# A change to a kernel

A Trainium2 kernel in raw Bass. Each change is traced through the code before it is run; then its result is given, and at the end why.

## The inputs

From the reference program:

~~~python
D_MODEL = 1024
BATCH = 1
SEQ = 512
DEPTH = 1
POOL_WIDTH = D_MODEL // 2
POOL_WINDOWS = (2, 4, 8, 16)
N_POOL_GROUPS = len(POOL_WINDOWS)
POOL_GROUP = POOL_WIDTH // N_POOL_GROUPS
HEAD_DIM = 64
N_HEADS = (D_MODEL // 2) // HEAD_DIM
N_KV = 2
HEADS_PER_KV = N_HEADS // N_KV
Q_WIDTH = N_HEADS * HEAD_DIM
KV_WIDTH = N_KV * HEAD_DIM
CMP_STRIDE = 16
CMP_BLOCK = 2 * CMP_STRIDE
CMP_HIDDEN = 4 * HEAD_DIM
SLC_BLOCK = 64
N_SELECT = 16
WINDOW = 512
Q_BLOCK = SLC_BLOCK
ALIBI_MAX = 8.0
MIX_SIZES = (POOL_WIDTH, Q_WIDTH, KV_WIDTH, KV_WIDTH, KV_WIDTH, KV_WIDTH, KV_WIDTH, KV_WIDTH, 3 * N_HEADS, 2 * D_MODEL)
MIX_IN = sum(MIX_SIZES)
V_SLOTS = (3, 5, 7)
D_FF = 2816
ALPHA = (2.0 * DEPTH) ** 0.25
BETA = (8.0 * DEPTH) ** -0.25
LN_EPS = 1e-5
NEG = -1e30
FORCE = 1e9
kernel_name = 'hybrid_pool_nsa_macaron_block'
~~~

The reference program's inputs, by name, type and shape:

~~~text
x: float32 [1, 512, 1024]
c: float32 [1, 1024]
ln_in_g: float32 [1024]
ln_in_b: float32 [1024]
w_ada: float32 [1, 1024, 9216]
b_ada: float32 [1, 9216]
ffn1_w_in: float32 [1, 1024, 5632]
ffn1_w_out: float32 [1, 2816, 1024]
ln1_g: float32 [1, 1024]
ln1_b: float32 [1, 1024]
w_mix_in: float32 [1, 1024, 3864]
pool_w: float32 [1, 4, 128, 128]
pool_scale: float32 [1, 512]
cmp_pos_k: float32 [1, 32, 64]
cmp_k_w1: float32 [1, 2048, 256]
cmp_k_w2: float32 [1, 256, 64]
cmp_pos_v: float32 [1, 32, 64]
cmp_v_w1: float32 [1, 2048, 256]
cmp_v_w2: float32 [1, 256, 64]
w_branch_a: float32 [1, 512, 1024]
w_branch_b: float32 [1, 512, 1024]
w_mix_out: float32 [1, 1024, 1024]
ln2_g: float32 [1, 1024]
ln2_b: float32 [1, 1024]
ffn2_w_in: float32 [1, 1024, 5632]
ffn2_w_out: float32 [1, 2816, 1024]
ln3_g: float32 [1, 1024]
ln3_b: float32 [1, 1024]
~~~

## The kernel

This version passes the check below. Parts that the changes do not touch are left out, as marked.

~~~python
import math
from contextlib import ExitStack
import numpy as np
import concourse.bass as bass
from concourse import mybir
F32 = mybir.dt.float32
F32R = mybir.dt.float32r
ALU = mybir.AluOpType
ACT = mybir.ActivationFunctionType
AX = mybir.AxisListType
P = 128
D = 1024
T = 512
KT = D // P
TT = T // P
F = 2816
FT = F // P
HEADS, HEAD = 8, 64
# ... lines 19 to 21 left out
N_CMP = T // STRIDE - 1
# ... lines 23 to 27 left out
EPS = 1e-5
# ... lines 29 to 36 left out
MIX_BANK = {n: i if i < 8 else i % 2 for i, n in enumerate(MIX8)}
B_FFN1 = 0
B_MIX = B_FFN1 + IN_PANELS + OUT_PANELS
# ... lines 40 to 52 left out
TURN_BANK = [4, 5, 7]
PT_T = 3 * P
PT_LEN = 13 * P
O_BANK = 6
FIRST = 6
HALF = T // 2
GROUP = 4
LATE = {1: [7], 2: [5, 6, 7]}
# ... lines 61 to 70 stand in the diff
FIRST_LOADS = [("p", 0), ("a", 0), ("a", 1), ("p", 1), ("a", 2), ("a", 3), ("p", 2), ("a", 4), ("a", 5), ("p", 3),
               ("a", 6), ("a", 7), ("p", 4), ("p", 5), ("p", 6)]
FIRST_SPLITS = [[1], [2], [3], [4], [], [5], [6], []]
AHEAD = 2
TOKEN_ACT = [1, 3]
LAST_ACT = [0, 2, 4, 6]
SBUF_BASE = 16512
O_X = SBUF_BASE
O_HHI = O_X + 4 * KT * T
O_HLO = O_HHI + 4 * KT * T
# ... lines 81 to 83 left out
O_ADARAW = O_WLO + 4 * 4096
O_ACC = O_ADARAW + 3 * 2048
O_SCR = O_ACC + 3 * 4096
# ... lines 87 to 94 left out
def part(h):
    return slice(HALF * h, HALF * h + HALF)
def low_ready(L, h, k):
    if k in LOW_DVE[h]:
        return "dve", len(LOW_DVE[0] + LOW_DVE[1]) * (L - 1) + len(LOW_DVE[0]) * h + LOW_DVE[h].index(k) + 1
# ... lines 100 to 103 left out
def build(nc, xT, cols, ada_w, ada1, ffn_in, ffn_out, mix_w, pool_w, branch_w, mixout_w,
          w1, w2, pos, ident_in, dist_in, cbias_in, cmask_in, icnt_in, out):
    with ExitStack() as ctx:
# ... lines 107 to 109 left out
        X = at("X", [P, KT, T], O_X)
        h_hi = at("h_hi", [P, KT, T], O_HHI, F32R)
        h_lo = at("h_lo", [P, KT, T], O_HLO, F32R)
# ... lines 113 to 117 left out
        scr = at("scr", [P, 4, T], O_SCR)
        hh = at("hh", [P, KT, T], O_ADARAW)
# ... lines 120 to 161 left out
        ident = at("ident", [P, P], o)
# ... lines 163 to 166 left out
        mod = at("mod", [P, 6, 8], o + 2432)
# ... lines 168 to 172 left out
        st = at("st", [P, 8, TT], o + 4352)
# ... lines 174 to 176 left out
        psum = ctx.enter_context(nc.psum_tensor("psum", [P, 8, T], F32))
# ... lines 178 to 201 left out
        s_added = sem("s_added")
        q_added = sem("q_added")
# ... lines 204 to 229 left out
        var_done = sem("var_done")
        std_done = sem("std_done")
# ... lines 232 to 235 left out
        h_hi_done = sem("h_hi_done")
        h_split = sem("h_split")
        half_made = sem("half_made")
        z_half = sem("z_half")
        sum_half = sem("sum_half")
        sq_half = sem("sq_half")
        q_half = sem("q_half")
        h_low_dve = sem("h_low_dve")
        h_low_pool = sem("h_low_pool")
        x_scaled = sem("x_scaled")
# ... lines 246 to 307 left out
        def _(sp):
            def panel(p, src, width=1024, slot=None):
                need(sp, split_done, p - 1)
                sp.dma_start(raw[:, slot, 0:width], src).then_inc(raw_landed[slot], 16)
# ... lines 312 to 317 left out
            def feed_forward(n):
# ... lines 319 to 329 left out
                if n == 2:
                    for p in range(GROUP):
                        need(sp, split_done, base + p - 1)
                        for i in range(2):
                            q, left = 6 * (2 * p + i), GROUP
                            while left:
                                w = min(left, 8 - q % 8)
                                to = (GROUP * (i + 1) - left) * P
# ... lines 338 to 368 left out
            for i in range(4):
                sp.dma_start(X[:, 2 * i:2 * i + 2, :], xT[:, 2 * i:2 * i + 2, :]).then_inc(
# ... lines 371 to 396 left out
            def branch_panel(i):
                m, j = divmod(i, 3)
                if m < KT:
                    src = branch_w[m, :, :] if j == 2 else mix_w[k8 + 2 * m + j, :, :]
# ... lines 401 to 413 left out
            for m in range(KT):
# ... lines 415 to 418 left out
                sp.dma_start(out[m, :, :], X[:, m, :]).then_inc(out_stored, 16)
            sp.wait_ge(out_stored, 16 * KT)
        @block.gpsimd
        def _(gp):
# ... lines 423 to 425 left out
            gp.memset(inv[:, 2:4], 1.0 / D).then_inc(memset_done, 1)
            def split(p, slot):
                gp.wait_ge(split_hi, p + 1)
                gp.tensor_tensor(w_lo[:, slot, :], raw[:, slot % 2, :], w_hi[:, slot, :].bitcast(F32),
                                 ALU.subtract).then_inc(split_done, 1)
# ... lines 431 to 458 left out
            def low(L, h, m):
                gp.wait_ge(h_hi_done, 8 + 16 * (L - 1) + 8 * h + m + 1)
                gp.tensor_tensor(h_lo[:, m, part(h)], hh[:, m, part(h)], h_hi[:, m, part(h)].bitcast(F32),
                                 ALU.subtract).then_inc(h_low_pool, 1)
# ... lines 463 to 490 left out
        def _(pe):
# ... lines 492 to 528 left out
            def first_norm():
                for m in range(KT):
# ... lines 531 to 533 left out
                    pe.matmul(psum[q:q + 32, 0, :], ones[:, 0:32], X[:, m, :], start=(m < 2), stop=(m >= 6))
# ... lines 535 to 545 left out
            def first_norm_row(i):
                pe.wait_ge(stats_small, i + 1)
                for t in range(TT):
                    ins = pe.matmul(psum[:, 2 + i, t * P:(t + 1) * P], st[:, (0, 5)[i], t:t + 1].broadcast_to([P, P]),
                                    ident[:, :], start=True, stop=True)
                ins.then_inc(rows_ready, 1)
            def last_norm():
                def columns(col, src):
                    for t in range(TT):
                        ins = pe.matmul(psum[:, 6, col + 2 * t:col + 2 * t + 2], src[:, t * P:(t + 1) * P], inv[:, 2:4],
                                        start=True, stop=True)
                    return ins
                def turn(t, tiles):
                    for m in tiles:
                        ins = pe.transpose(psum[:, 2 * t + m // 4, (m % 4) * P:(m % 4) * P + P],
                                           X[:, m, t * P:(t + 1) * P], ident[:, :])
                    return ins
                pe.wait_ge(s_added, S0[3] + 6)
                columns(0, scr[:, 0, :])
                pe.wait_ge(z_done, Z0[3] + 8)
                for b in (5, 7):
# ... lines 567 to 573 stand in the diff
                        if half == 0 and t == 3:
                            pe.wait_ge(var_done, 6)
                        turn(t, range(4 * half, 4 * half + 4)).then_inc(tokens_turned, 1)
                for m in range(KT):
                    half = m // 4
                    if m % 4 == 0:
                        pe.wait_ge(tokens_act, 2 * half + 2)
                        pe.wait_ge(tokens_dve, 2 * half + 2)
                    for t in range(TT):
                        ins = pe.transpose(psum[:, 2 * (m % 4) + half, t * P:(t + 1) * P],
                                           tokens[:, t, m * P:(m + 1) * P], ident[:, :])
                    ins.then_inc(turned_back, 1)
            def turned_sums(L, h):
                late = len(LATE[L])
                for i, added in enumerate((sum_half, q_half)):
                    pe.wait_ge(added, ZH0[L] + late * (h + 1))
                    for t in range(2):
                        to = HALF * i + P * t
                        ins = pe.transpose(psum[:, SUM_BANK, to:to + P], scr[:, i, HALF * h + P * t:HALF * h + P * t + P],
                                           ident[:, :])
                ins.then_inc(stats_ready, 1)
            def rows(L, h):
                pe.wait_ge(stats_small, 2 * L + h + 1)
                for i in range(2):
# ... lines 598 to 604 stand in the diff
                    turned_sums(L, h)
                if step == ROWS_AT[h]:
                    rows(L, h)
            def group(L):
                p0 = (B_MIX, B_FFN2)[L - 1]
                for h in range(2):
                    for k in range(KT):
# ... lines 612 to 616 left out
                        if h == 0 and k % 2 == 0:
                            pe.wait_ge(split_done, p0 + k // 2 + 1)
                        for m in range(GROUP):
                            ins = product(psum[:, GROUP_BANK[L][m], part(h)], k // 2, GROUP * (k % 2) + m,
                                          h_hi[:, k, part(h)], h_lo[:, k, part(h)], k == 0, k == KT - 1)
# ... lines 622 to 625 left out
            def feed_forward(n):
# ... lines 627 to 632 left out
                if n == 1:
                    for i in range(FIRST * KT):
# ... lines 635 to 647 left out
                        ins = product(bank(m), (i // 8) % 4, i % 8, h_hi[:, k, :], h_lo[:, k, :], k == 0, k == KT - 1)
# ... lines 649 to 920 left out
            for m in range(LATE[2][0]):
# ... lines 922 to 930 left out
                    ins = product(bank(m % 2), p % 4, k, mixed_hi[:, k, :], mixed_lo[:, k, :],
                                  k == 0, k == KT - 1)
                ins.then_inc(panels_used, 1)
            pe.wait_ge(ada_taken, 6)
            for h in range(2):
                for i, m in enumerate(LATE[2]):
                    p = B_MIXOUT + m
# ... lines 938 to 944 stand in the diff
                        ins = product(psum[:, (m + h) % 2, part(h)], p % 4, k, mixed_hi[:, k, part(h)],
                                      mixed_lo[:, k, part(h)], k == 0, k == KT - 1)
                        if k == KT - 1:
                            ins.then_inc(panels_used if h else half_made, 1)
                        if h == 1:
                            beside(2, 0, KT * i + k)
            feed_forward(2)
        @block.scalar
        def _(act):
            chain = [0]
            def link(ins):
                chain[0] += 1
                ins.then_inc(act_chain, 1)
                act.wait_ge(act_chain, chain[0])
            def split(p, slot, filled):
                act.wait_ge(raw_landed[slot % 2], 16 * filled)
                need(act, panels_used, p - 3)
                act.activation(w_hi[:, slot, :], raw[:, slot % 2, :], ACT.Copy).then_inc(split_hi, 1)
            todo = [0]
            def split_before(used):
                while todo[0] < min(used + 3, N_PANELS):
                    p = todo[0]
                    split(p, p % 4, loads_of(p))
                    todo[0] += 1
            def wait_used(used):
                split_before(used)
                act.wait_ge(panels_used, used)
# ... lines 972 to 978 stand in the diff
                act.activation(arow[:, k, :], psum[:, 6 + k % 2, 0:2 * P],
                               ACT.Copy).then_inc(first_rows_taken, 1)
            def norm():
                act.wait_ge(var_done, 1)
                act.activation(st[:, 4, :], st[:, 3, :], ACT.Sqrt).then_inc(std_done, 1)
                first_row(0)
                def make_h(m):
                    act.wait_ge(xhat_done, m + 1)
                    act.wait_ge(first_mod, m + 1)
                    act.activation(hbuf[:, m, :], X[:, m, :], ACT.Identity,
                                   bias=mod[:, 1, m:m + 1], scale=mod[:, 0, m:m + 1]).then_inc(h_made, 1)
                def make_hi(m):
                    act.wait_ge(h_made, m)
                    act.activation(h_hi[:, m, :], hbuf[:, m, :], ACT.Copy).then_inc(h_hi_done, 1)
                act.wait_ge(scaled, 1)
                act.activation(scr[:, 2, :], bank(2), ACT.Copy).then_inc(rows_copied, 1)
                act.wait_ge(xhat_done, 1)
                act.wait_ge(first_mod, 1)
                act.activation(h_hi[:, 0, :], X[:, 0, :], ACT.Identity,
                               bias=mod[:, 1, 0:1], scale=mod[:, 0, 0:1]).then_inc(h_hi_done, 1)
                act.activation(scr[:, 3, :], bank(3), ACT.Copy).then_inc(rows_copied, 1)
# ... lines 1000 to 1012 left out
                    scale_x(0, m)
            def scale_x(L, m):
                act.wait_ge(xhat_done, (8, 24, 40)[L] if L else m + 1)
                act.activation(X[:, m, :], X[:, m, :], ACT.Identity,
                               bias=mod[:, 3, m:m + 1], scale=mod[:, 2, m:m + 1]).then_inc(x_scaled, 1)
            def square_half(L, i, h):
# ... lines 1019 to 1051 stand in the diff
                if L == 2:
                    square_half(2, 1, 1)
                make(0, 1)
                make(0, 2)
                square_half(L, late - 1, 1)
                make(0, 3)
                make(0, 4)
                split_before(p0 + 1)
# ... lines 1060 to 1071 left out
                for m in range(1, KT):
                    make(1, m)
                split_before(p0 + 2)
                for m in range(4):
                    scale_x(L, m)
                split_before(p0 + 3)
                for m in range(4, KT):
# ... lines 1079 to 1085 stand in the diff
                act.wait_ge(var_done, 6)
                act.activation(st[:, 4, :], st[:, 3, :], ACT.Sqrt).then_inc(std_done, 1)
                act.wait_ge(shift_made, 1)
                for half in range(2):
                    for t in TOKEN_ACT:
                        act.wait_ge(tokens_turned, 4 * half + t + 1)
                        act.activation(tokens[:, t, 512 * half:512 * half + 512], bank(2 * t + half), ACT.Identity,
                                       bias=st[:, 7, t:t + 1], scale=st[:, 5, t:t + 1]).then_inc(tokens_act, 1)
                act.wait_ge(mod_ready, 4)
                for m in LAST_ACT:
                    act.wait_ge(turned_back, m + 1)
                    act.activation(X[:, m, :], bank(2 * (m % 4) + m // 4), ACT.Identity,
                                   bias=mod[:, 3, m:m + 1], scale=mod[:, 2, m:m + 1]).then_inc(last_act, 1)
            def feed_forward(n):
                base, cb = in_base(n), chunk_base(n)
                def chunk(it, c2, b=None):
                    c = 2 * it + c2
                    if not (isinstance(c, int) and c == 0):
                        act.wait_ge(hidden_made, cb + c)
                        act.activation(act_hi[:, c - 1, :] if isinstance(c, int) else
                                       act_hi[:, bass.ds(c - 1, 1), :].rearrange("p o t -> p (o t)"),
                                       scr[:, 1 - c2, :], ACT.Copy).then_inc(act_hi_done, 1)
# ... lines 1108 to 1111 left out
                    act.activation(scr[:, c2, :], bank(2 * c2 if b is None else b), ACT.Tanh,
# ... lines 1113 to 1115 left out
                if n == 1:
                    split_before(base + 5)
                    act.wait_ge(panels_used, base + FIRST)
                    for c in range(FIRST // 2):
                        chunk(c // 2, c % 2, 2 * c)
                        if c == 0:
                            split_before(base + 6)
                else:
                    split_before(base + 4)
                    act.wait_ge(panels_used, base + GROUP)
                    chunk(0, 0, 2)
                    split_before(base + 5)
                    chunk(0, 1, 4)
                    split_before(base + 6)
# ... lines 1130 to 1141 left out
                act.activation(act_hi[:, FT - 1, :], scr[:, (FT - 1) % 2, :], ACT.Copy).then_inc(act_hi_done, 1)
            act.dma_start(colv[:, :], cols[:, :]).then_inc(cols_landed, 16)
            act.dma_start(ident[:, :], ident_in[:, :]).then_inc(ident_landed, 16)
            act.wait_ge(cols_landed, 16)
            act.activation(cact[:, :], colv[:, C_C:C_C + 8], ACT.Tanh, scale=0.5).then_inc(c_tanh, 1)
            for m in range(0, KT, 2):
                act.wait_ge(x_landed[m // 2], 16)
                act.activation(hbuf[:, m, :], X[:, m, :], ACT.Square).then_inc(sq_done, 1)
# ... lines 1150 to 1161 left out
            def take_u(g):
                act.activation(pads[:, g % 2, 16:528], bank(2 + g), ACT.Copy).then_inc(act_evac, 1)
            def pool_high(g):
                act.wait_ge(pool_delta, g + 2)
                act.activation(pool_hi[:, g, :], pads[:, 2 + g % 2, 16:528], ACT.Copy).then_inc(pool_hi_done, 1)
            def take_q(j):
                wait_used(taken(f"q{j}"))
                act.activation(qT[:, j, :], bank(MIX_BANK[f"q{j}"]), ACT.Copy, scale=HEAD ** -0.5).then_inc(act_evac, 1)
# ... lines 1170 to 1188 left out
            act.activation(sq, hb, ACT.Square).then_inc(cmp_sq, 1)
# ... lines 1190 to 1196 left out
            for br, name in enumerate(("kslc", "kwin")):
                wait_used(taken(name))
                act.activation(kT[:, br, :], bank(MIX_BANK[name]), ACT.Copy).then_inc(act_evac, 1)
# ... lines 1200 to 1206 left out
            def take_turned(u, i):
# ... lines 1208 to 1213 left out
                src = bank(TURN_BANK[i % 3], w * len(heads)).rearrange("p (h c) -> p h c", c=w)
                act.activation(dst, src, ACT.Copy).then_inc(turned_act, 1)
            def take_heads(j):
                act.wait_ge(o_made, 2 * j + 2)
                act.activation(o_hi[:, j, :], bank(O_BANK), ACT.Copy).then_inc(o_hi_done, 1)
            for t in range(TT):
                exps(0, t)
            for v, name in enumerate(("vslc", "vwin")):
                wait_used(taken(name))
                act.activation(vT[:, v, :], bank(MIX_BANK[name]), ACT.Copy).then_inc(act_evac, 1)
# ... lines 1224 to 1227 left out
            for s in range(1, NPU + 1):
# ... lines 1229 to 1238 left out
                if s in (4, 6):
                    split_before(B_BRANCH + s // 2 - 2)
                if s < NPU:
                    exps(s, 3)
            for m in range(KT):
# ... lines 1244 to 1252 left out
                act.activation(mixed_hi[:, m, :], tab[:, m % 2, 0, :], ACT.Copy).then_inc(br_hi, 1)
            act.preload_act_table(ACT.Sqrt)
            for m in range(LATE[2][0]):
                split_before(B_MIXOUT + m + 1)
                square(2, m)
            split_before(B_FFN2 - 2)
            norm_halves(2)
            feed_forward(2)
            act.preload_act_table(ACT.Sqrt)
            for m in range(KT):
                split_before(B_FFN2 + IN_PANELS + 3 * m + 3)
# ... lines 1264 to 1267 left out
        def _(dve):
            chain = [0]
            def link(ins):
                chain[0] += 1
                ins.then_inc(dve_chain, 1)
                dve.wait_ge(dve_chain, chain[0])
            def sums(L, m):
                if m == 0 or m == KT - 1:
                    return
                if m > 1:
                    dve.wait_ge(s_added, S0[L] + m - 1)
                dve.wait_ge(z_done, Z0[L] + m + 1)
                a = X[:, 0, :] if m == 1 else scr[:, 0, :]
                dve.tensor_tensor(scr[:, 0, :], a, X[:, m, :], ALU.add).then_inc(s_added, 1)
# ... lines 1282 to 1288 stand in the diff
                for i in range(2):
                    ins = dve.tensor_reduce(colp[:, 4 * i:4 * i + 4],
                                            bank(b + i).rearrange("p (m c) -> p m c", c=P), AX.X, ALU.add)
                link(ins)
                dve.tensor_tensor(ada[:, 8 * chunk:8 * chunk + 8], colp[:, 0:8],
                                  colv[:, C_BADA + 8 * chunk:C_BADA + 8 * chunk + 8],
                                  ALU.add).then_inc(ada_taken, 1)
            def norm_columns(L):
                g = colv[:, C_LNG + 8 * L:C_LNG + 8 * L + 8]
                b = colv[:, C_LNB + 8 * L:C_LNB + 8 * L + 8]
                if L < 3:
                    sh = ada[:, 24 * L:24 * L + 8]
                    sc = ada[:, 24 * L + 8:24 * L + 16]
                    link(dve.tensor_scalar(mod[:, 5, :], sc, 1.0, None, ALU.add))
                    dve.scalar_tensor_tensor(mod[:, 0, :], mod[:, 5, :], -0.5, g, ALU.mult, ALU.mult)
                    link(dve.tensor_tensor(mod[:, 1, :], mod[:, 5, :], b, ALU.mult))
                    dve.tensor_scalar(mod[:, 2, :], g, -0.5 * ALPHA, None, ALU.mult)
                    dve.tensor_scalar(mod[:, 3, :], b, ALPHA, None, ALU.mult)
                    dve.tensor_tensor(mod[:, 1, :], mod[:, 1, :], sh, ALU.add).then_inc(mod_ready, 1)
                else:
                    dve.tensor_scalar(mod[:, 2, :], g, -0.5, None, ALU.mult)
                    dve.tensor_scalar(mod[:, 3, :], b, 1.0, None, ALU.mult).then_inc(mod_ready, 1)
            def norm(L):
                if L == 0:
                    dve.wait_ge(x_stats, 1)
                    dve.tensor_copy(st[:, 0:2, :].rearrange("p i t -> p t i"),
                                    psum[:, 1, 0:2 * TT].rearrange("p (t i) -> p t i", i=2)).then_inc(stats_small, 1)
                    dve.wait_ge(stats_small, 1)
                    link(dve.tensor_tensor(st[:, 2, :], st[:, 0, :], st[:, 0, :], ALU.mult))
                else:
                    dve.wait_ge(last_turned, 2)
                    link(dve.tensor_reduce(st[:, 1, :], bank(7).rearrange("p (t c) -> p t c", c=P), AX.X, ALU.add))
                    dve.wait_ge(stats_ready, 5)
                    dve.scalar_tensor_tensor(st[:, 0, :], st[:, 1, :], 1.0 / D, psum[:, 6, 0:2 * TT:2], ALU.mult,
                                             ALU.add).then_inc(stats_small, 1)
                    dve.wait_ge(sq_done, Q0[3] + 8)
                    link(dve.tensor_reduce(st[:, 6, :], scr[:, 3, :].rearrange("p (t c) -> p t c", c=P), AX.X, ALU.add))
                    link(dve.scalar_tensor_tensor(st[:, 1, :], st[:, 6, :], 1.0 / D, psum[:, 6, 2 * TT:4 * TT:2],
                                                  ALU.mult, ALU.add))
                    dve.wait_ge(mean_squared, 1)
                link(dve.tensor_tensor(st[:, 3, :], st[:, 1, :], st[:, 2, :], ALU.subtract))
                dve.tensor_scalar(st[:, 3, :], st[:, 3, :], 0.0, EPS, ALU.max, ALU.add).then_inc(var_done, 1)
                dve.wait_ge(std_done, 6 if L else 1)
                link(dve.reciprocal(st[:, 5, :], st[:, 4, :]))
                link(dve.tensor_tensor(st[:, 6, :], st[:, 5, :], st[:, 5, :], ALU.mult))
                link(dve.tensor_tensor(st[:, 6, :], st[:, 6, :], st[:, 3, :], ALU.mult))
                if L == 0:
                    link(dve.tensor_scalar(st[:, 6, :], st[:, 6, :], -0.5, 1.5, ALU.mult, ALU.add))
                    dve.tensor_tensor(st[:, 5, :], st[:, 5, :], st[:, 6, :], ALU.mult).then_inc(stats_small, 1)
# ... lines 1338 to 1388 stand in the diff
                b = ROW_BANK[L][h]
                dve.wait_ge(rows_ready, 2 * L + h + 1)
                dve.tensor_tensor(X[:, m, part(h)], X[:, m, part(h)], psum[:, b, 0:HALF], ALU.subtract).then_inc(scaled, 1)
                dve.wait_ge(scaled, n)
                dve.tensor_tensor(X[:, m, part(h)], X[:, m, part(h)], psum[:, b, HALF:], ALU.mult).then_inc(xhat_done, 1)
# ... lines 1394 to 1407 stand in the diff
                    late_tile(2, 1, 0)
                    late_sum(2, 1, 0)
                    late_square(2, 0, 0)
                    late_square(2, 1, 0)
                late_tile(L, last, 0)
                late_sum(L, last, 0)
                late_square(L, last, 0)
# ... lines 1415 to 1449 left out
            def last_tokens():
                dve.wait_ge(stats_small, 2 * 3 + 2)
                dve.scalar_tensor_tensor(st[:, 7, :], st[:, 0, :], -1.0, st[:, 5, :], ALU.mult,
# ... lines 1453 to 1460 left out
                for m in range(KT):
                    if m not in LAST_ACT:
                        dve.wait_ge(turned_back, m + 1)
                        dve.tensor_scalar(X[:, m, :], bank(2 * (m % 4) + m // 4), mod[:, 2, m:m + 1],
                                          mod[:, 3, m:m + 1], ALU.mult, ALU.add).then_inc(last_dve, 1)
            def ada_unit(phase, step, q):
# ... lines 1467 to 1475 left out
                else:
                    dve.wait_ge(ada_used, u - N_ADA[phase] + 1)
                    dve.scalar_tensor_tensor(a, ada_raw[:, q % 3, :], sc, a, ALU.mult, ALU.add).then_inc(ada_used, 1)
            def feed_forward(n):
                base, cb = in_base(n), chunk_base(n)
                def lo(c, b):
# ... lines 1482 to 1487 left out
                    dve.tensor_tensor(lo_, scr[:, b, :], hi.bitcast(F32), ALU.subtract).then_inc(act_split, 1)
                def chunk(it, c2, with_ada, b=None):
# ... lines 1490 to 1494 left out
                    dve.scalar_tensor_tensor(scr[:, c2, :], scr[:, c2, :], 1.0, bank(b0),
                                             ALU.add, ALU.mult).then_inc(gated, 1)
# ... lines 1497 to 1504 left out
                    dve.tensor_tensor(scr[:, c2, :], scr[:, c2, :], bank(b0 + 1), ALU.mult).then_inc(hidden_made, 1)
# ... lines 1506 to 1519 left out
            def residual(L, gate_chunk, factor, used):
# ... lines 1521 to 1524 left out
                for m in range(tiles):
# ... lines 1526 to 1534 left out
                    if m == 3:
                        dve.wait_ge(ada_taken, cols0 + chunks)
                        dve.wait_ge(x_scaled, 8 * L)
                        norm_columns(L)
                    dve.wait_ge(panels_used, used(m))
                    dve.wait_ge(x_scaled, 8 * (L - 1) + m + 1)
                    dve.scalar_tensor_tensor(X[:, m, :], bank(y_bank + m % 2), mod[:, 4, m:m + 1], X[:, m, :],
                                             ALU.mult, ALU.add).then_inc(z_done, 1)
# ... lines 1543 to 1547 left out
            for q in range(4):
                dve.memset(pick[32 * q:32 * q + 1, q // 2:q // 2 + 1], 1.0 / D).then_inc(pick_made, 1)
# ... lines 1550 to 1557 left out
            dve.tensor_scalar(mod[:, 3, :], b0, ALPHA, None, ALU.mult).then_inc(mod_ready, 1)
            for m in range(1, KT, 2):
                dve.wait_ge(x_landed[m // 2], 16)
                dve.tensor_tensor(hbuf[:, m, :], X[:, m, :], X[:, m, :], ALU.mult).then_inc(x_squared, 1)
            dve.wait_ge(x_summed, 1)
            dve.tensor_copy(sqsum[:, :], bank(0)).then_inc(x_sums_taken, 1)
            def first_columns(k):
# ... lines 1565 to 1570 left out
                dve.scalar_tensor_tensor(mod[:, 1, k:k + 1], shift_, colv[:, C_BADA + k:C_BADA + k + 1],
                                         mod[:, 5, k:k + 1], ALU.add, ALU.add).then_inc(first_mod, 1)
            def first_low(L, k):
                dve.wait_ge(h_hi_done, 8 * L + k + 1)
                dve.tensor_tensor(h_lo[:, k, :], hbuf[:, k, :], h_hi[:, k, :].bitcast(F32),
                                  ALU.subtract).then_inc(h_split, 1)
            def first_tile(m):
# ... lines 1578 to 1581 left out
                dve.tensor_tensor(X[:, m, :], X[:, m, :], scr[:, 2, :] if m else bank(2),
                                  ALU.subtract).then_inc(scaled, 1)
# ... lines 1584 to 1616 left out
            for kv, name in enumerate(("kc", "vc")):
                dve.wait_ge(panels_used, B_MIX + GROUP)
                for half in range(2):
                    for r in range(2):
                        for g in range(GROUPS):
                            src = psum[64 * g:64 * g + 64, kv, r:T:2].rearrange("p (n i) -> p i n", i=8)
# ... lines 1623 to 1629 left out
            for g, w in enumerate(WINDOWS):
# ... lines 1631 to 1647 left out
                dve.tensor_tensor(s[:, 16:32], head, u[:, 16:32], ALU.subtract).then_inc(pool_delta, 1)
                if g >= 1:
                    dve.wait_ge(pool_hi_done, g)
                    dve.tensor_tensor(pool_lo[:, g - 1, :], pads[:, 2 + (g - 1) % 2, 16:528],
                                      pool_hi[:, g - 1, :].bitcast(F32), ALU.subtract).then_inc(pool_split, 1)
            dve.wait_ge(pool_hi_done, 4)
            dve.tensor_tensor(pool_lo[:, 3, :], pads[:, 3, 16:528],
                              pool_hi[:, 3, :].bitcast(F32), ALU.subtract).then_inc(pool_split, 1)
# ... lines 1656 to 1662 left out
            dve.scalar_tensor_tensor(scr[:, 0, 0:256], sq, 1.0, hb, ALU.add, ALU.mult).then_inc(cmp_act, 1)
# ... lines 1664 to 1676 left out
            dve.tensor_scalar(G[:, :, :], gt, 0.5, 0.5, ALU.mult, ALU.add).then_inc(gates_taken, 1)
            Pv = Pc[:, :, :, 0:N_CMP]
            dve.wait_ge(mixc_landed, 16 * 5)
            for t in range(TT):
                dve.wait_ge(cmp_scored, t // 2 + 1)
                col = (t % 2) * HEADS * N_CMP
                src = psum[:, 6 + t // 2, col:col + HEADS * N_CMP].rearrange("p (j g n) -> p g j n", g=2, n=N_CMP)
# ... lines 1684 to 1690 left out
            dve.tensor_tensor(Pm, Pm, over_blocks(cst[:, 0, :]), ALU.subtract).then_inc(cmp_shifted, 1)
# ... lines 1692 to 1712 left out
            def scales(u, part):
                j, br = PAIR_UNITS[u]
                ts = slice(0, 3) if part == 0 else slice(3, 4)
# ... lines 1716 to 1719 left out
                dve.tensor_tensor(pscl[:, cs].rearrange("p (t h) -> p t h", h=2),
                                  pscl[:, cs].rearrange("p (t h) -> p t h", h=2),
                                  G[:, ts, c:c + 3 * HPG + 1:3 * HPG], ALU.mult).then_inc(scales_made, 1)
# ... lines 1723 to 1728 left out
            def take_turned(u, i):
# ... lines 1730 to 1735 left out
                src = bank(TURN_BANK[i % 3], w * len(heads)).rearrange("p (h c) -> p h c", c=w)
                dve.tensor_copy(dst, src).then_inc(turned_dve, 1)
            def take_heads(j):
                dve.wait_ge(o_hi_done, j + 1)
                dve.tensor_tensor(o_lo[:, j, :], bank(O_BANK), o_hi[:, j, :].bitcast(F32),
                                  ALU.subtract).then_inc(o_split, 1)
# ... lines 1742 to 1748 left out
            for g in range(4):
                dve.wait_ge(poolout_hi, g + 1)
                dve.scalar_tensor_tensor(pool_lo[:, g, :], bank(4 + g), colv[:, C_PSCALE + g:C_PSCALE + g + 1],
                                         pool_hi[:, g, :].bitcast(F32), ALU.mult, ALU.subtract).then_inc(poolout_split, 1)
# ... lines 1753 to 1774 left out
            def mixed_lo_part(m):
                dve.wait_ge(br_hi, m + 1)
                dve.tensor_tensor(mixed_lo[:, m, :], tab[:, m % 2, 0, :], mixed_hi[:, m, :].bitcast(F32),
                                  ALU.subtract).then_inc(br_split, 1)
            for m in range(KT):
# ... lines 1780 to 1783 left out
                for q in range(2):
                    dve.wait_ge(br_tanh, 2 * m + q + 1)
                    dve.scalar_tensor_tensor(tab[:, m % 2, q, :], tab[:, m % 2, q, :], 1.0, bank(b + 2 + q),
                                             ALU.add, ALU.mult).then_inc(br_gated, 1)
                dve.wait_ge(br_gated, 2 * m + 2)
                dve.tensor_tensor(tab[:, m % 2, 0, :], tab[:, m % 2, 0, :], tab[:, m % 2, 1, :],
                                  ALU.add).then_inc(br_mixed, 1)
# ... lines 1791 to 1874 left out
~~~

## The check

Each version is built for the chip and then run in the instruction-level simulator with its race detector on. The run must end, and the outputs must be finite and agree with the reference within bounds. A version can fail by a data race, a semaphore race, a deadlock, NaN or inf, wrong values, a read of memory that it has not written, or a refusal by the build. The simulator fills memory that was never written with NaN and refuses most reads of bytes that still belong to an earlier tile. The race detector takes semaphore waits and drains, with what follows from them, as order. Queue order serves between TensorE's matmuls and transposes, except in the row-tile case below; on another engine it does not order a compute instruction's write after an earlier compute instruction's read, whatever the distance. It also counts as data races, when nothing orders them, two engines on one PSUM bank and 32-partition quadrant, reads included; two matmuls from different row tiles of one tiling mode into one bank and quadrant; and two Pool instructions in which different Q7 cores both read or both write the same 16 partitions, the cores being counted from each operand's start partition. A wait on an engine's compute instruction covers its earlier compute instructions. Most reads of SBUF or PSUM bytes last written under another tensor's name are refused, padding included.

## Change 1, to the kernel above

~~~diff
--- before.py
+++ after.py
@@ -61,10 +61,12 @@
 GROUP_BANK = {1: [0, 1, 2, 3], 2: [2, 3, 4, 5]}
 SUM_BANK = 6
 ROW_BANK = {1: [7, 5], 2: [7, 1]}
+LOW_BANK = {1: 4, 2: 0}
 SUMS_AT, ROWS_AT = (4, 1), (13, 5)
 Z0 = {1: 0, 2: 7, 3: 12}
 ZH0 = {1: 0, 2: 2}
-S0 = {1: 0, 2: 6, 3: 10}
+S0 = {1: 0, 2: 7, 3: 14}
+QA0 = {1: 0, 2: 6, 3: 10}
 Q0 = {1: 4, 2: 11, 3: 16}
 LOW_DVE = [[0, 5], [0]]
 LOW_POOL = [[k for k in range(KT) if k not in LOW_DVE[h]] for h in range(2)]
@@ -567,7 +569,7 @@
                     for t in range(TT):
                         ins = pe.transpose(psum[:, b, t * P:(t + 1) * P], X[:, KT - 1, t * P:(t + 1) * P], ident[:, :])
                     ins.then_inc(last_turned, 1)
-                pe.wait_ge(q_added, S0[3] + 6)
+                pe.wait_ge(q_added, QA0[3] + 6)
                 columns(2 * TT, scr[:, 1, :]).then_inc(stats_ready, 1)
                 for half in range(2):
                     for t in range(TT):
@@ -598,7 +600,7 @@
                     for t in range(2):
                         to = HALF * i + P * t
                         ins = pe.transpose(psum[:, ROW_BANK[L][h], to:to + P],
-                                           st[:, (7, 5)[i], 2 * h + t:2 * h + t + 1].broadcast_to([P, P]), ident[:, :])
+                                           st[:, (7, 6)[i], 2 * h + t:2 * h + t + 1].broadcast_to([P, P]), ident[:, :])
                 ins.then_inc(rows_ready, 1)
             def beside(L, h, step):
                 if step == SUMS_AT[h]:
@@ -938,7 +940,7 @@
                     if h == 0 and i < 2:
                         pe.wait_ge(z_done, Z0[2] + m - 1)
                     else:
-                        pe.wait_ge(z_half, ZH0[2] + 3 * h + i - 1)
+                        pe.wait_ge(sum_half, ZH0[2] + 3 * h + i - 1)
                     if h == 0:
                         pe.wait_ge(split_done, p + 1)
                     for k in range(KT):
@@ -972,7 +974,7 @@
             def square(L, m):
                 act.wait_ge(z_done, Z0[L] + m + 1)
                 if m >= 2:
-                    act.wait_ge(q_added, S0[L] + max(m - 2, 1))
+                    act.wait_ge(q_added, QA0[L] + max(m - 2, 1))
                 act.activation(scr[:, 2 + m % 2, :], X[:, m, :], ACT.Square).then_inc(sq_done, 1)
             def first_row(k):
                 act.wait_ge(first_rows, k + 1)
@@ -1019,33 +1021,34 @@
                 m = LATE[L][i]
                 n = ZH0[L] + len(LATE[L]) * h + i
                 act.wait_ge(z_half, n + 1)
-                if i >= 2:
-                    act.wait_ge(q_half, n - 1)
-                else:
-                    act.wait_ge(q_added, S0[L] + m - 2)
-                act.activation(scr[:, 2 + m % 2, part(h)], X[:, m, part(h)], ACT.Square).then_inc(sq_half, 1)
+                if m < KT - 1:
+                    act.wait_ge(q_added, QA0[L] + m - 2)
+                to = psum[:, ROW_BANK[L][h], 0:HALF] if m == KT - 1 else scr[:, 2 + m % 2, part(h)]
+                act.activation(to, X[:, m, part(h)], ACT.Square).then_inc(sq_half, 1)
             def norm_halves(L):
                 p0 = (B_MIX, B_FFN2)[L - 1]
                 late = len(LATE[L])
                 def root(h):
                     act.wait_ge(var_done, 2 * L + h)
-                    act.activation(st[:, 4, 2 * h:2 * h + 2], st[:, 3, 2 * h:2 * h + 2], ACT.Sqrt).then_inc(std_done, 1)
+                    act.activation(psum[:, ROW_BANK[L][h], 10:12], psum[:, ROW_BANK[L][h], 8:10],
+                                   ACT.Sqrt).then_inc(std_done, 1)
                 def make_first(h):
                     act.wait_ge(xhat_done, 8 + 16 * (L - 1) + 8 * h + 1)
                     act.activation(h_hi[:, 0, part(h)], X[:, 0, part(h)], ACT.Identity,
                                    bias=mod[:, 1, 0:1], scale=mod[:, 0, 0:1]).then_inc(h_hi_done, 1)
                 def make(h, m):
                     act.wait_ge(xhat_done, 8 + 16 * (L - 1) + 8 * h + m + 1)
-                    act.activation(hh[:, m, part(h)], X[:, m, part(h)], ACT.Identity,
+                    to = psum[:, LOW_BANK[L], 0:HALF] if m in LOW_DVE[h] else hh[:, m, part(h)]
+                    act.activation(to, X[:, m, part(h)], ACT.Identity,
                                    bias=mod[:, 1, m:m + 1], scale=mod[:, 0, m:m + 1]).then_inc(h_made, 1)
                     act.wait_ge(h_made, 7 + 14 * (L - 1) + 7 * h + m)
-                    act.activation(h_hi[:, m, part(h)], hh[:, m, part(h)], ACT.Copy).then_inc(h_hi_done, 1)
+                    act.activation(h_hi[:, m, part(h)], to, ACT.Copy).then_inc(h_hi_done, 1)
                 for i in range(late):
                     square_half(L, i, 0)
-                split_before(p0 - 1)
                 root(0)
                 if L == 2:
                     square_half(2, 0, 1)
+                split_before(p0 - 1)
                 split_before(p0)
                 act.wait_ge(mod_ready, L + 1)
                 make_first(0)
@@ -1079,7 +1082,7 @@
                     scale_x(L, m)
             def last_norm():
                 act.wait_ge(last_turned, 1)
-                act.wait_ge(q_added, S0[3] + 6)
+                act.wait_ge(q_added, QA0[3] + 6)
                 act.activation(scr[:, 3, :], bank(5), ACT.Square).then_inc(sq_done, 1)
                 act.wait_ge(stats_small, 2 * 3 + 1)
                 act.activation(st[:, 2, :], st[:, 0, :], ACT.Square).then_inc(mean_squared, 1)
@@ -1282,7 +1285,7 @@
             def squares(L, m):
                 dve.wait_ge(sq_done, Q0[L] + m + 1)
                 if m > 1:
-                    dve.wait_ge(q_added, S0[L] + m - 1)
+                    dve.wait_ge(q_added, QA0[L] + m - 1)
                 a = scr[:, 2, :] if m == 1 else scr[:, 1, :]
                 dve.tensor_tensor(scr[:, 1, :], a, scr[:, 2 + m % 2, :], ALU.add).then_inc(q_added, 1)
             def modulation(b, chunk):
@@ -1338,51 +1341,60 @@
                 else:
                     dve.scalar_tensor_tensor(st[:, 5, :], st[:, 6, :], 3.0, st[:, 5, :], ALU.subtract,
                                              ALU.mult).then_inc(stats_small, 1)
+            def late_bank(L, i, h):
+                return 5 - h if L == 1 else (LATE[L][i] + h) % 2
+            def late_parts(L):
+                for i, m in enumerate(LATE[L]):
+                    dve.wait_ge(x_scaled, 8 * (L - 1) + m + 1)
+                    dve.wait_ge(s_added, S0[L] + LATE[L][0] - 1 + i)
+                    dve.tensor_tensor(scr[:, 0, :], scr[:, 0, :], X[:, m, :], ALU.add).then_inc(s_added, 1)
             def late_tile(L, i, h):
                 late = LATE[L]
                 m = late[i]
-                b = 5 - h if L == 1 else (m + h) % 2
                 if h == 0:
                     dve.wait_ge(half_made, (0, 0, 1)[L] + i + 1)
                 else:
                     dve.wait_ge(panels_used, (0, B_MIX, B_FFN2)[L] - len(late) + i + 1)
-                dve.wait_ge(x_scaled, 8 * (L - 1) + m + 1)
-                dve.scalar_tensor_tensor(X[:, m, part(h)], psum[:, b, part(h)], mod[:, 4, m:m + 1], X[:, m, part(h)],
-                                         ALU.mult, ALU.add).then_inc(z_half, 1)
+                if h == 0 and i == 0:
+                    dve.wait_ge(s_added, S0[L] + 7)
+                dve.scalar_tensor_tensor(X[:, m, part(h)], psum[:, late_bank(L, i, h), part(h)], mod[:, 4, m:m + 1],
+                                         X[:, m, part(h)], ALU.mult, ALU.add).then_inc(z_half, 1)
             def late_sum(L, i, h):
-                n = ZH0[L] + len(LATE[L]) * h + i
-                dve.wait_ge(z_half, n + 1)
                 if i:
-                    dve.wait_ge(sum_half, n)
-                else:
-                    dve.wait_ge(s_added, S0[L] + LATE[L][0] - 1)
-                dve.tensor_tensor(scr[:, 0, part(h)], scr[:, 0, part(h)], X[:, LATE[L][i], part(h)],
-                                  ALU.add).then_inc(sum_half, 1)
+                    dve.wait_ge(sum_half, ZH0[L] + len(LATE[L]) * h + i)
+                m = LATE[L][i]
+                dve.scalar_tensor_tensor(scr[:, 0, part(h)], psum[:, late_bank(L, i, h), part(h)], mod[:, 4, m:m + 1],
+                                         scr[:, 0, part(h)], ALU.mult, ALU.add).then_inc(sum_half, 1)
             def late_square(L, i, h):
                 n = ZH0[L] + len(LATE[L]) * h + i
+                m = LATE[L][i]
                 dve.wait_ge(sq_half, n + 1)
                 if i:
                     dve.wait_ge(q_half, n)
                 else:
-                    dve.wait_ge(q_added, S0[L] + LATE[L][0] - 1)
-                dve.tensor_tensor(scr[:, 1, part(h)], scr[:, 1, part(h)], scr[:, 2 + LATE[L][i] % 2, part(h)],
-                                  ALU.add).then_inc(q_half, 1)
+                    dve.wait_ge(q_added, QA0[L] + LATE[L][0] - 1)
+                src = psum[:, ROW_BANK[L][h], 0:HALF] if m == KT - 1 else scr[:, 2 + m % 2, part(h)]
+                dve.tensor_tensor(scr[:, 1, part(h)], src, scr[:, 1, part(h)], ALU.add).then_inc(q_half, 1)
             def variance(L, h):
                 ts = slice(2 * h, 2 * h + 2)
+                stats = psum[:, ROW_BANK[L][h], 0:16]
                 dve.wait_ge(stats_ready, 2 * (L - 1) + h + 1)
-                link(dve.tensor_reduce(st[:, 0:2, ts],
+                dve.wait_ge(q_half, ZH0[L] + len(LATE[L]) * (h + 1))
+                link(dve.tensor_reduce(stats[:, 0:4].rearrange("p (i t) -> p i t", i=2),
                                        bank(SUM_BANK).rearrange("p (i t c) -> p i t c", i=2, c=P), AX.X, ALU.add))
-                link(dve.scalar_tensor_tensor(st[:, 2, ts], st[:, 0, ts], D ** -2.0, st[:, 0, ts], ALU.mult, ALU.mult))
-                link(dve.scalar_tensor_tensor(st[:, 3, ts], st[:, 1, ts], 1.0 / D, st[:, 2, ts], ALU.mult, ALU.subtract))
-                dve.tensor_scalar(st[:, 3, ts], st[:, 3, ts], 0.0, EPS, ALU.max, ALU.add).then_inc(var_done, 1)
-                dve.tensor_scalar(st[:, 7, ts], st[:, 0, ts], 1.0 / D, None, ALU.mult)
+                link(dve.tensor_scalar(st[:, 7, ts], stats[:, 0:2], 1.0 / D, None, ALU.mult))
+                link(dve.scalar_tensor_tensor(st[:, 2, ts], stats[:, 0:2], 1.0 / D, st[:, 7, ts], ALU.mult, ALU.mult))
+                link(dve.scalar_tensor_tensor(stats[:, 6:8], stats[:, 2:4], 1.0 / D, st[:, 2, ts],
+                                              ALU.mult, ALU.subtract))
+                dve.tensor_scalar(stats[:, 8:10], stats[:, 6:8], 0.0, EPS, ALU.max, ALU.add).then_inc(var_done, 1)
             def factor(L, h):
                 ts = slice(2 * h, 2 * h + 2)
+                stats = psum[:, ROW_BANK[L][h], 0:16]
                 dve.wait_ge(std_done, 2 * L + h)
-                link(dve.reciprocal(st[:, 5, ts], st[:, 4, ts]))
-                link(dve.tensor_tensor(st[:, 6, ts], st[:, 5, ts], st[:, 5, ts], ALU.mult))
-                link(dve.tensor_tensor(st[:, 6, ts], st[:, 6, ts], st[:, 3, ts], ALU.mult))
-                dve.scalar_tensor_tensor(st[:, 5, ts], st[:, 6, ts], 3.0, st[:, 5, ts], ALU.subtract,
+                link(dve.reciprocal(st[:, 5, ts], stats[:, 10:12]))
+                link(dve.tensor_tensor(stats[:, 12:14], stats[:, 8:10], st[:, 5, ts], ALU.mult))
+                link(dve.tensor_tensor(stats[:, 14:16], stats[:, 12:14], st[:, 5, ts], ALU.mult))
+                dve.scalar_tensor_tensor(st[:, 6, ts], stats[:, 14:16], 3.0, st[:, 5, ts], ALU.subtract,
                                          ALU.mult).then_inc(stats_small, 1)
             def normalize(L, h, m):
                 n = 8 + 16 * (L - 1) + 8 * h + m + 1
@@ -1394,14 +1406,16 @@
             def first_h(L, h):
                 dve.wait_ge(mod_ready, L + 1)
                 dve.wait_ge(xhat_done, 8 + 16 * (L - 1) + 8 * h + 1)
-                link(dve.tensor_scalar(hh[:, 0, part(h)], X[:, 0, part(h)], mod[:, 0, 0:1], mod[:, 1, 0:1],
-                                       ALU.mult, ALU.add))
+                link(dve.tensor_scalar(psum[:, LOW_BANK[L] if h else SUM_BANK, 0:HALF], X[:, 0, part(h)],
+                                       mod[:, 0, 0:1], mod[:, 1, 0:1], ALU.mult, ALU.add))
             def low(L, h, k):
                 dve.wait_ge(h_hi_done, 8 + 16 * (L - 1) + 8 * h + k + 1)
-                dve.tensor_tensor(h_lo[:, k, part(h)], hh[:, k, part(h)], h_hi[:, k, part(h)].bitcast(F32),
+                src = psum[:, SUM_BANK if k == 0 and h == 0 else LOW_BANK[L], 0:HALF]
+                dve.tensor_tensor(h_lo[:, k, part(h)], src, h_hi[:, k, part(h)].bitcast(F32),
                                   ALU.subtract).then_inc(h_low_dve, 1)
             def norm_halves(L):
                 last = len(LATE[L]) - 1
+                late_parts(L)
                 if L == 2:
                     late_tile(2, 0, 0)
                     late_sum(2, 0, 0)
~~~

### Trace

1. Hunks in order.
- Tables: new `LOW_BANK` {1: 4, 2: 0}; `S0` becomes 0, 7, 14; `QA0` keeps the old 0, 6, 10 for `q_added`.
- PE `last_norm`: the `q_added` wait uses `QA0`.
- PE `rows`: source row `st` 5 becomes 6.
- PE mixout halves: `z_half` wait becomes `sum_half`.
- ACT `square`: `QA0`. `square_half`: tile 7 goes to PSUM `ROW_BANK[L][h]`, with the `q_half` wait removed.
- ACT `root`: reads and writes `ROW_BANK` columns 8:12. `make`: a `LOW_DVE` tile goes to `LOW_BANK`. `split_before(p0 - 1)` moves after `root(0)`.
- ACT `last_norm` and DVE `squares`: `QA0`.
- DVE: new `late_parts`; `late_sum` reads PSUM; `late_square`, `variance` and `factor` use `ROW_BANK`.
- DVE `first_h` and `low`: banks 6 and `LOW_BANK` replace `hh`. `late_parts(L)` is called first in `norm_halves`.

2. `s_added` counts. L=1: `sums` increments for m=1..6, which is 6, and `late_parts` adds 1, giving 7. L=2: m=1..4 gives 4, and three late tiles give 3, reaching 14. L=3 reaches 14+6=20, and PE waits `S0[3] + 6` = 20. `late_parts` waits 0+6 for L=1, and 7+4, +5, +6 for L=2, each value reached by the add before it. `q_added` still totals 6, 10, 16, matching `QA0`.

3. Does `late_tile` overwrite X while `late_parts` reads it? The first late tile waits `s_added, S0[L] + 7`, the last `late_parts` increment. The same wait orders scr 0 for the first `late_sum` of both halves. `x_scaled` is waited in `late_parts`. Algebraically, scr0 + X + gate*psum equals the old sum.

4. `late_sum` no longer waits `z_half`. It reads PSUM, `mod` 4 and scr 0, none written by `late_tile`, so it needs no such wait. Who then orders the new X for `normalize`? `late_square` waits `sq_half`, and ACT reached that after `z_half, n + 1`; this order carries through. PSUM inputs: one per instruction here, the other tensor being SBUF, so the second-input-reads-zero rule of the Trainium skill's "PSUM — Partial Sum Buffer" is kept.

5. PE reuse of banks 0 and 1 in L=2. Banks by `(m + h) % 2`: h=0 uses 1, 0, 1; h=1 uses 0, 1, 0. At h=0, i=2 PE waits `sum_half` 2+1=3, tile 5. At h=1, i=0 it waits 4, tile 6 in bank 0. At i=1 it waits 5, tile 7 in bank 1. At i=2 it waits 6, tile 5 of h=1 in bank 0. Each is the last reader of the bank about to be written, since `late_sum` follows `late_tile` for every printed tile.

6. Squares. For L=2, m=5 goes to scr 3, last read by `squares(2, 3)`, count 3; the wait is `QA0 + 3`. m=6 goes to scr 2, last read at m=4, and waits `QA0 + 4`. Half 1 uses the other columns. Tile 7 goes to bank 7 (h=0), or 5 / 1 (h=1). In L=1, bank 5 was read by `late_tile` and `late_sum` of h=0; the ACT write waits for `z_half` of h=1, later on DVE, and a wait covers earlier instructions. In L=2, h=1, bank 1 was read for tile 6; tile 7's `z_half` covers that if its `late_sum` stands before tile 7. Those h=1 calls are in lines left out; the h=0 calls have that order.

7. `variance` writes stats columns 0:4 of the bank whose columns 0:256 `late_square` reads. Is that write ordered? The added wait `q_half, ZH0[L] + len(LATE[L]) * (h + 1)` completes that read. The reduction output is [p, 2, 2], matching the reduced [p, i, t, c]. Columns 0:2 are sums, 2:4 square sums, 6:8 raw variance, 8:10 clamped variance plus EPS, 10:12 root, 12:16 factor temporaries: all written before being read. Mean times sum/D is the squared mean.

8. `root` touches the bank after `var_done`; DVE returns after `std_done`. In `factor`, v*r then v*r*r, minus 3, times r goes to `st` 6: the former value, now in 6, and `rows` reads (7, 6). PE overwrites the bank only after `stats_small`, when those reads are complete. Every write is fp32, as the PSUM write rule asks. No engine meets another in the bank.

9. ACT reordering. Could delaying `split_before(p0 - 1)` block `root(0)`? For L=2, `split_before(B_FFN2 - 2)` already covered panels through p0. The h=1 pass reuses panels split for h=0. `square_half(2, 0, 1)` needs only PE's h=1 tile 5 and DVE, plus `root(0)`, issued before it. For L=1, `square_half` of h=0 already required the last product's panels. No cycle appears.

10. Bank 6 as `first_h(L, 0)` output. It is written after `variance` linked its read of bank 6. The next PE writer is `turned_sums(L, 1)` at step 1. `group` waits for the low part of each k, and `low(L, 0, 0)` is what k=0 needs. The exact `beside` line in `group` is left out; the mixout loop calls it after the product. With that placement, k=0's wait completes the DVE read first.

11. `LOW_BANK`. `make(0, 5)` writes bank 4 or 0, formerly holding the last h=1 tile. It waits for `xhat_done` of tile 5, and in ACT order stands after `square_half(L, late - 1, 1)`. If the last h=1 `late_sum` stands beside its tile, DVE reads are covered. The DVE order itself is in lines left out.

12. `first_h(L, 1)` overwrites what `make(0, 5)` wrote. Could `low(L, 0, 5)` still need it? The counts in `low_ready` put (0, 5) before (1, 0). `rows(L, 1)` runs at step 5; after the k=5 product that means `low(L, 0, 5)` has completed before `rows_ready`, hence before `normalize(L, 1, 0)`, whose `xhat_done` `first_h` waits for. ACT's read of the bank is behind `h_hi_done`, which that `low` awaited. This closes with `beside` after the product.

13. Do PE group writes meet these banks? L=1: group 0..3, low 4, rows 7 and 5, sums 6. L=2: group 2..5, low 0, rows 7 and 1, sums 6. All disjoint. Half 1 of the group waits for `low(L, 1, 0)` at k=0, so later PE use of bank 4 or 0 follows its last DVE read. Pool still reads only `LOW_POOL` tiles of `hh`, which `make` still writes; no Pool instruction touches PSUM.

14. Weighing. No printed line shows a wrong count, operand, value or cycle. The riskiest new access is the reuse of `LOW_BANK` by `make(0, 5)` and then `first_h(L, 1)`; it is closed by the `xhat_done` waits, given the unseen DVE order in steps 6 and 11. If a fault exists it would be a PSUM race there. The forecast is a pass.

Verdict before the run: it passes the check (chance of passing: 79 in 100).

### Result

The version passed the check. It also gave the right result on a Trainium2 chip.

## Why change 1 passed

A near version deadlocked:

~~~text
DeadlockException: Deadlock detected!
simulate(): machine quiescent with 54 timeline(s) still parked — deadlock:
  core 0 I-1109: parked on SemWait { wait: SyncWait { sync_type: semaphore, id: 122, ant_name: Some("split_hi"), wait_mode: sem_ge_imm, wait_value: Some(118), wait_reg: None }, receive_overhead_ns: 35 }
  core 0 I-4352: parked on SemWait { wait: SyncWait { sync_type: semaphore, id: 173, ant_name: Some("q_half"), wait_mode: sem_ge_imm, wait_value: Some(5), wait_reg: None }, receive_overhead_ns: 29 }
[cut]
~~~

From that version to this one:

~~~diff
--- before.py
+++ after.py
@@ -1022,5 +1022,6 @@
                 n = ZH0[L] + len(LATE[L]) * h + i
                 act.wait_ge(z_half, n + 1)
-                act.wait_ge(q_added, QA0[L] + m - 2)
+                if m < KT - 1:
+                    act.wait_ge(q_added, QA0[L] + m - 2)
                 to = psum[:, ROW_BANK[L][h], 0:HALF] if m == KT - 1 else scr[:, 2 + m % 2, part(h)]
                 act.activation(to, X[:, m, part(h)], ACT.Square).then_inc(sq_half, 1)
~~~

The easiest place to break is `square_half` for tile 7 in L=2. `q_added` stands at 6 after L=1. Tiles 0 to 4 then give four increments through `squares`, for m=1 to 4, so it reaches 10 before the late tiles. Tiles 5 and 6 wait for 6+3=9 and 6+4=10. Tile 7 would wait for 6+5=11, which only the first addition of the last norm can supply.

The near version waits unconditionally. ACT then never squares tile 7 and `sq_half` stays short. DVE cannot pass `late_square(2, 2, 0)`, so `q_half` stays at 4. The message's `q_half` wait for 5 fits PE's `turned_sums(2, 0)`, which waits for `ZH0[2] + 3` = 5; `variance(2, 0)` has the same count, but DVE is held before it. `split_hi` at 118 is likely a later panel that ACT never splits.

`if m < KT - 1:` prevents this. The wait protects reuse of the scr 2 and 3 buffers, and tile 7 no longer writes there: `to` is `ROW_BANK`. In L=1 the same expression gives 5, which six increments meet. The kernel before the change used `q_half` for `i >= 2` instead. The rule comes from the code's counts: a wait must not need an increment that its own engine holds back.

The trace in hindsight. The forecast was right. Step 6 came closest: it gives tiles 5 and 6 the waits `QA0 + 3` and `QA0 + 4`, and sends tile 7 to the row bank. It never tests what tile 7 would wait for, 11 against a reachable 10, and step 9's "No cycle appears" does not examine that guard. Steps 6, 10, 11 and 12 rested on left-out lines: the h=1 order on DVE and the place of `beside` in `group`. The pass settles those doubts for the simulator, and the chip run gave the right result.

To carry over. When a late tile's square moves to another buffer and its wait is rewritten as a formula in the tile index, evaluate the formula for the last tile of each norm and compare it with the increments that can occur before that point. Keep the wait only for tiles that still write the buffer it protects.
